# Transformer layer with three-branch attention, pooling branch, feed-forward and final norm

A Trainium2 kernel in Tile, and a series of changes to it. Each change is traced through the code, then its result is given.

The kernel splits each fp32 operand of its large products into a rounded F32R part and a remainder, and `mm3` accumulates three matmuls per term in PSUM. It projects keys, values and queries, runs the pooling branch, then interleaves score, softmax and value steps over query tiles and head pairs, with gate matmuls as filler. The tail merges the branches through `w_out` into the residual `acc`, in two halves of 512 columns, and runs the feed-forward block in eight groups of 512 hidden rows. Sums of squares for the two last norms are gathered by `square_into` in `sqa` and `sq` and reduced on TensorE by `sumsq_r`, whose `bcast` spreads the result over `r2B`. The code states no semaphore wait: waits come, among others, from tile dependencies, from slots, which a tile gives back after its last access, and from memory that tiles of a closed pool held.

## The inputs

The reference program's inputs, by name, type and shape:

~~~text
x: float32 [1, 1024, 1024]
norm_mix: float32 [1, 1024]
w_in: float32 [1, 1024, 3864]
cmp_pe_k: float32 [1, 32, 64]
cmp_pe_v: float32 [1, 32, 64]
cmp_k_w1: float32 [1, 2048, 256]
cmp_k_w2: float32 [1, 256, 64]
cmp_v_w1: float32 [1, 2048, 256]
cmp_v_w2: float32 [1, 256, 64]
w_branch_attn: float32 [1, 512, 1024]
pool_w: float32 [1, 4, 128, 128]
pool_scale: float32 [1, 512]
w_branch_pool: float32 [1, 512, 1024]
w_out: float32 [1, 1024, 1024]
norm_mlp: float32 [1, 1024]
w_ff1: float32 [1, 1024, 4096]
w_ff2: float32 [1, 4096, 1024]
norm_final: float32 [1024]
~~~

## The kernel

This version passes the check below.

~~~python
from contextlib import ExitStack
import numpy as np
import concourse.bass as bass
import concourse.tile as tile
from concourse import mybir
F32 = mybir.dt.float32
F32R = mybir.dt.float32r
BF16 = mybir.dt.bfloat16
AF = mybir.ActivationFunctionType
ALU = mybir.AluOpType
AX = mybir.AxisListType
PSUM = bass.MemoryType.PSUM
DRAM = bass.MemoryType.DRAM
P = 128
S = 1024
D = 1024
NT = S // P
NK = D // P
HALF = 512
NH = 8
DH = 64
NG = 2
NCB = 64
WT = 4
FF = 4096
EPS = 1e-6
NEG = -1e30
C_Q, C_KC, C_VS, C_KW, C_GATE, C_POOL, C_GA, C_GB = 0, 512, 896, 1024, 1280, 1304, 1816, 2840
def build(tc, a, out, dbg=None):
    nc = tc.nc
    dbg = dbg or {}
    SUB, ADD, MUL, MAX = ALU.subtract, ALU.add, ALU.mult, ALU.max
    def f(ap):
        return ap.bitcast(F32)
    def dump(name, ap):
        if name in dbg:
            nc.sync.dma_start(dbg[name], ap)
    root = ExitStack()
    def pool(stack, name, bufs=1, space=None, side=None):
        kw = dict(name=name, bufs=bufs, reuse_waits="tile")
        if space is DRAM:
            kw.pop("reuse_waits")
        if space is not None:
            kw["space"] = space
        if side is not None:
            kw["side"] = side
        return stack.enter_context(tc.tile_pool(**kw))
    def mm3(ps, terms, first=True, last=True):
        n = len(terms)
        for i, (sh, sl, mh, ml) in enumerate(terms):
            nc.tensor.matmul(ps, lhsT=sh, rhs=mh, start=first and i == 0, stop=False)
            nc.tensor.matmul(ps, lhsT=sh, rhs=ml, start=False, stop=False)
            nc.tensor.matmul(ps, lhsT=sl, rhs=mh, start=False, stop=last and i == n - 1)
    def sub(eng, lo, src, hi):
        eng.tensor_tensor(lo, src, f(hi), op=SUB)
    cp = pool(root, "const")
    xgp = pool(root, "xg")
    dram = pool(root, "dram", space=DRAM)
    gmix = cp.tile([P, NK], F32, name="gmix")
    nc.sync.dma_start(gmix, a["norm_mix"])
    XH = [xgp.tile([P, S], F32R, tag=f"xh{k}", name=f"xh{k}") for k in range(NK)]
    XL = [xgp.tile([P, S], F32R, tag=f"xl{k}", name=f"xl{k}") for k in range(NK)]
    ident = cp.tile([P, P], F32, name="ident")
    identb = cp.tile([P, P], BF16, name="identb")
    maskb = cp.tile([P, 2, P], BF16, name="maskb")
    cmpmask = cp.tile([P, NT, NCB], BF16, name="cmpmask")
    cosT = cp.tile([P, NT, 8], F32, name="cosT")
    sinT = cp.tile([P, NT, 8], F32, name="sinT")
    cosC = cp.tile([P, 8], F32, name="cosC")
    sinC = cp.tile([P, 8], F32, name="sinC")
    invcnt = cp.tile([P, 4, 16], F32, name="invcnt")
    vcol = cp.tile([P, 1], F32, name="vcol")
    peT = cp.tile([P, 2, 16], F32, name="peT")
    pscale = cp.tile([P, 4], F32, name="pscale")
    gmlp = cp.tile([P, NK], F32, name="gmlp")
    gfin = cp.tile([P, NK], F32, name="gfin")
    ones = cp.tile([P, P], F32, name="ones")
    ss = cp.tile([P, NT], F32, name="ss")
    rcol = cp.tile([P, NT], F32, name="rcol")
    rhalf = cp.tile([P, NT], F32, name="rhalf")
    req = cp.tile([P, NT], F32, name="req")
    sg = cp.tile([P, NT, 24], F32, name="sg")
    rB = cp.tile([P, S], F32, name="rB")
    def rsqrt(y, src, wk, n):
        ms = wk.tile([P, NT], F32, name="rs_ms", bufs=2)[:, :n]
        sq = wk.tile([P, NT], F32, name="rs_sq", bufs=2)[:, :n]
        y0 = wk.tile([P, NT], F32, name="rs_y", bufs=2)[:, :n]
        t0 = wk.tile([P, NT], F32, name="rs_t", bufs=2)[:, :n]
        nc.vector.tensor_scalar(ms, src, 1.0 / D, EPS, op0=MUL, op1=ADD)
        nc.scalar.activation(sq, ms, AF.Sqrt)
        nc.vector.reciprocal(y0, sq)
        nc.vector.tensor_tensor(t0, y0, y0, op=MUL)
        nc.vector.tensor_tensor(t0, t0, ms, op=MUL)
        nc.vector.tensor_scalar(t0, t0, -0.5, 1.5, op0=MUL, op1=ADD)
        nc.vector.tensor_tensor(y, y0, t0, op=MUL)
    def bcast(dst, col, ps, wk):
        n = col.shape[1]
        dg = wk.tile([P, HALF], F32, name="sq", bufs=1)
        for j in range(n):
            js = slice(j * P, (j + 1) * P)
            nc.vector.tensor_scalar(dg[:, js], ident, col[:, j:j + 1], None, op0=MUL)
            nc.tensor.matmul(ps[:, js], lhsT=ones, rhs=dg[:, js], start=True, stop=True)
        nc.scalar.copy(dst, ps[:, :n * P])
    def rope(eng, v, nh, cos, sin, wk):
        cb = cos[:, None, None, :].to_broadcast([P, nh, 2, 8])
        sb = sin[:, None, :].to_broadcast([P, nh, 8])
        A = wk.tile([P, 8, 2, 8], F32, name="ropeA", bufs=2)[:, :nh]
        B = wk.tile([P, 8, 2, 8], F32, name="ropeB", bufs=2)[:, :nh]
        x = v[:, :, 0:16].rearrange("p h (b e) -> p h b e", b=2)
        eng.tensor_tensor(A, x, cb, op=MUL)
        eng.tensor_tensor(B[:, :, 0], x[:, :, 1], sb, op=MUL)
        eng.tensor_tensor(B[:, :, 1], x[:, :, 0], sb, op=MUL)
        eng.tensor_tensor(x[:, :, 0], A[:, :, 0], B[:, :, 0], op=SUB)
        eng.tensor_tensor(x[:, :, 1], A[:, :, 1], B[:, :, 1], op=ADD)
    def cols(w, c0, n, k0=0, nk=NK):
        return w[k0 * P:(k0 + nk) * P, c0:c0 + n].rearrange("(k p) c -> p k c", p=P)
    strm = pool(root, "strm")
    def load(src, lo_eng=None, blk=None):
        _, na, n = src.shape
        raw = strm.tile([P, 1024], F32, tag="wraw", name="wraw", bufs=2)
        if blk is None:
            hi = strm.tile([P, 1024], F32R, tag="whi", name="whi", bufs=2)
            lo = strm.tile([P, 1024], F32R, tag="wlo", name="wlo", bufs=2)
        else:
            hi = blk.tile([P, 560], F32R, tag="bhi", name="bhi", bufs=5)
            lo = blk.tile([P, 560], F32R, tag="blo", name="blo", bufs=5)
        v, h, l = raw[:, :na * n], hi[:, :na * n], lo[:, :na * n]
        nc.sync.dma_start(v.rearrange("p (a n) -> p a n", a=na), src)
        nc.scalar.copy(h, v)
        sub(lo_eng or nc.gpsimd, l, v, h)
        return h.rearrange("p (a n) -> p a n", a=na), l.rearrange("p (a n) -> p a n", a=na)
    attn = ExitStack()
    vk = pool(attn, "vk")
    vst = [vk.tile([P, NT, NG, P], F32R, name=f"vst{b}") for b in range(2)]
    vch = vk.tile([DH, NG, P], F32R, name="vch")
    kds = vk.tile([P, NG, NCB + S], F32R, name="kds")
    kdw = vk.tile([P, NG, S], F32R, name="kdw")
    qd = [dram.tile([P, 2 * NH * DH], F32, name=f"qd{t}") for t in range(NT)]
    gbd = [[dram.tile([P, HALF], F32, name=f"gbd{m}_{h}") for h in range(2)] for m in range(NK)]
    tad = [[dram.tile([P, HALF], F32, name=f"tad{m}_{h}") for h in range(2)] for m in range(NK)]
    kvctx = ExitStack()
    kvp = pool(kvctx, "kv", side="right")
    kvA = kvp.tile([P, NT, 512], F32, name="kvA")
    blkctx = ExitStack()
    blk = pool(blkctx, "blk")
    with ExitStack() as st:
        pa = pool(st, "pa")
        ps0 = pool(st, "ps0", bufs=8, space=PSUM)
        acc = [ps0.tile([P, HALF], F32, name="acc0") for _ in range(NT)]
        for k in range(NK):
            xr = pa.tile([P, S], F32, name="xr", bufs=3)
            wr = pa.tile([P, HALF], F32, name="wr", bufs=2)
            wh = pa.tile([P, HALF], F32R, name="wh", bufs=3)
            wl = pa.tile([P, HALF], F32R, name="wl", bufs=3)
            nc.sync.dma_start(wr, a["w_in"][k * P:(k + 1) * P, C_KC:C_KC + HALF])
            nc.sync.dma_start(xr, a["xT"][k * P:(k + 1) * P, :])
            nc.scalar.copy(wh, wr)
            sub(nc.gpsimd, wl, wr, wh)
            for h in range(2):
                sl = slice(h * HALF, (h + 1) * HALF)
                nc.vector.tensor_scalar(XH[k][:, sl], xr[:, sl], gmix[:, k:k + 1], None, op0=MUL)
                nc.vector.scalar_tensor_tensor(XL[k][:, sl], xr[:, sl], gmix[:, k:k + 1], f(XH[k][:, sl]),
                                               op0=MUL, op1=SUB)
            for t in range(NT):
                sl = slice(t * P, (t + 1) * P)
                mm3(acc[t], [(XH[k][:, sl], XL[k][:, sl], wh, wl)], first=k == 0, last=k == NK - 1)
            if k == 0:
                for t_, n_ in ((ident, "ident"), (identb, "identb"), (maskb, "maskb"), (cmpmask, "cmpmask"),
                               (cosT, "cosT"), (sinT, "sinT"), (cosC, "cosC"), (sinC, "sinC"),
                               (invcnt, "invcnt"), (vcol, "vcol"), (peT, "peT"), (pscale, "pool_scale"),
                               (gmlp, "norm_mlp"), (gfin, "norm_final")):
                    nc.sync.dma_start(t_, a[n_])
                nc.gpsimd.memset(ones, 1.0)
            xt = pa.tile([P, D], F32, name="xt", bufs=2)
            nc.sync.dma_start(xt, a["x"][k * P:(k + 1) * P, :])
            nc.scalar.activation(xt, xt, AF.Square, accum_out=ss[:, k:k + 1])
        rsqrt(rcol, ss, pa, NT)
        nc.vector.tensor_scalar(rhalf, rcol, 0.5, None, op0=MUL)
        nc.vector.tensor_scalar(req, rcol, 0.125, None, op0=MUL)
        for t in range(NT):
            rc = rcol[:, t:t + 1]
            nc.scalar.activation(kvA[:, t, 0:384], acc[t][:, 0:384], AF.Copy, scale=rc)
            vv = acc[t][:, 384:512].rearrange("p (g d) -> p g d", g=NG)
            nc.vector.tensor_scalar(vst[0][:, t, :, 0:DH], vv, rc, None, op0=MUL)
            nc.vector.scalar_tensor_tensor(vst[0][:, t, :, DH:P], vv, rc, f(vst[0][:, t, :, 0:DH]),
                                           op0=MUL, op1=SUB)
    psTctx = ExitStack()
    psT = pool(psTctx, "psT", bufs=2, space=PSUM)
    def dup(ap):
        n = ap.shape[1]
        return ap[:, :, None, :].to_broadcast([P, n, 2, DH])
    with ExitStack() as st:
        psF = pool(st, "psF", bufs=4, space=PSUM)
        psH = pool(st, "psH", bufs=2, space=PSUM)
        wkA = pool(st, "wkA", side="right")
        def compress(kv):
            X = wkA.tile([P, 16, NG, NCB], F32, name="X")
            Xh = wkA.tile([P, 16, NG, NCB], F32R, name="Xh")
            Xl = wkA.tile([P, 16, NG, NCB], F32R, name="Xl")
            nc.gpsimd.memset(X[DH:P, :, :, NCB - 1:NCB], 0.0)
            for t4 in range(NT // 4):
                ps = psT.tile([P, HALF], F32, name="psT")
                for j in range(4):
                    nc.tensor.transpose(ps[:, j * P:(j + 1) * P], kvA[:, 4 * t4 + j, kv * P:(kv + 1) * P], ident)
                for jj in range(2):
                    rows = slice(jj * DH, (jj + 1) * DH)
                    c0 = 32 * t4 - jj
                    lo = 1 if c0 < 0 else 0
                    for g in range(NG):
                        src = ps[g * DH:(g + 1) * DH].rearrange("p (b l) -> p l b", l=16)[:, :, lo:]
                        dst = X[rows, :, g, c0 + lo:c0 + 32]
                        pe = peT[rows, kv][:, :, None].to_broadcast([DH, 16, 32 - lo])
                        nc.vector.tensor_tensor(dst, src, pe, op=ADD)
            hid = psH.tile([P, HALF], F32, name="psH")[:, :256]
            w1 = a["cmp_k_w1" if kv == 0 else "cmp_v_w1"]
            for c in range(4):
                cs = slice(4 * c, 4 * c + 4)
                nc.scalar.copy(Xh[:, cs], X[:, cs])
                sub(nc.vector, Xl[:, cs], X[:, cs], Xh[:, cs])
                wh, wl = load(w1[:, cs, :], nc.vector if c % 2 else nc.gpsimd)
                mm3(hid, [(Xh[:, 4 * c + l].rearrange("p g b -> p (g b)"),
                           Xl[:, 4 * c + l].rearrange("p g b -> p (g b)"), wh[:, l], wl[:, l])
                          for l in range(4)], first=c == 0, last=c == 3)
            w2 = wkA.tile([P, 2, DH], F32, name="w2", bufs=1)
            w2h = wkA.tile([P, 2, DH], F32R, name="w2h", bufs=1)
            w2l = wkA.tile([P, 2, DH], F32R, name="w2l", bufs=1)
            nc.sync.dma_start(w2, cols(a["cmp_k_w2" if kv == 0 else "cmp_v_w2"], 0, DH, 0, 2))
            nc.scalar.copy(w2h, w2)
            sub(nc.gpsimd, w2l, w2, w2h)
            g1 = wkA.tile([P, 256], F32, name="g1", bufs=1)
            g2 = wkA.tile([P, 256], F32, name="g2", bufs=1)
            nc.scalar.activation(g1, hid, AF.Square)
            nc.vector.tensor_scalar(g1, g1, 0.044715, 1.0, op0=MUL, op1=ADD)
            nc.vector.tensor_tensor(g1, g1, hid, op=MUL)
            nc.scalar.activation(g2, g1, AF.Tanh, scale=0.7978845608028654)
            nc.vector.scalar_tensor_tensor(g1, g2, 1.0, hid, op0=ADD, op1=MUL)
            hps = psH.tile([P, HALF], F32, name="psH")[:, :256].rearrange("p (c r) -> p c r", c=2)
            for c in range(2):
                nc.tensor.transpose(hps[:, c], g1[:, c * P:(c + 1) * P], ident)
            hh = wkA.tile([P, 2, P], F32R, name="hh", bufs=1)
            hl = wkA.tile([P, 2, P], F32R, name="hl", bufs=1)
            nc.scalar.copy(hh, hps)
            nc.vector.tensor_tensor(hl, hps, f(hh), op=SUB)
            cps = psH.tile([P, HALF], F32, name="psH")[:, :DH]
            mm3(cps, [(hh[:, c], hl[:, c], w2h[:, c], w2l[:, c]) for c in range(2)])
            if kv == 0:
                kc = wkA.tile([P, 2, DH], F32, name="kc", bufs=1)
                for e in range(2):
                    nc.scalar.activation(kc[:, e], cps, AF.Copy, scale=0.5)
                rope(nc.vector, kc, 2, cosC, sinC, wkA)
                dump("kcmp", kc[:, 0])
                tp = psH.tile([P, HALF], F32, name="psH")[:, :P]
                nc.tensor.transpose(tp, kc.rearrange("p e d -> p (e d)"), ident)
                tp = tp.rearrange("p (g b) -> p g b", g=NG)
                kh = kds[:, :, 0:NCB]
                nc.scalar.copy(kh, tp)
                nc.vector.tensor_tensor(kh[DH:P], tp[DH:P], f(kh[DH:P]), op=SUB)
            else:
                vc = wkA.tile([P, DH], F32, name="vc", bufs=1)
                vh = wkA.tile([P, P], F32R, name="vh", bufs=1)
                nc.scalar.activation(vc, cps, AF.Copy, scale=0.5)
                dump("vcmp", vc)
                nc.scalar.copy(vh[:, 0:DH], vc)
                sub(nc.vector, vh[:, DH:P], vc, vh[:, 0:DH])
                for g in range(NG):
                    nc.vector.tensor_copy(vch[:, g], f(vh[g * DH:(g + 1) * DH]))
        def keys(t, br, dst):
            c0 = 256 + 128 * br
            ps = psT.tile([P, HALF], F32, name="psT")[:, :P]
            rope(nc.vector, kvA[:, t, c0:c0 + 128].rearrange("p (h d) -> p h d", d=DH), NG, cosT[:, t], sinT[:, t], wkA)
            nc.tensor.transpose(ps, kvA[:, t, c0:c0 + P], ident)
            for g in range(NG):
                src = ps[g * DH:(g + 1) * DH]
                nc.scalar.copy(dst[0:DH, g], src)
                nc.vector.tensor_tensor(dst[DH:P, g], src, f(dst[0:DH, g]), op=SUB)
        def block_w(c0, n):
            return [load(cols(a["w_in"], c0, n, 2 * c, 2), nc.vector, blk) for c in range(4)]
        def block2(w):
            for t in range(NT):
                sl = slice(t * P, (t + 1) * P)
                ps = psF.tile([P, HALF], F32, name="psF")
                mm3(ps[:, :280], [(XH[k][:, sl], XL[k][:, sl], w[k // 2][0][:, k % 2], w[k // 2][1][:, k % 2])
                                  for k in range(NK)])
                rc = rcol[:, t:t + 1]
                nc.scalar.activation(kvA[:, t, 384:512], ps[:, 0:128], AF.Copy, scale=rc)
                vv = ps[:, 128:256].rearrange("p (g d) -> p g d", g=NG)
                nc.vector.tensor_scalar(vst[1][:, t, :, 0:DH], vv, rc, None, op0=MUL)
                nc.vector.scalar_tensor_tensor(vst[1][:, t, :, DH:P], vv, rc, f(vst[1][:, t, :, 0:DH]),
                                               op0=MUL, op1=SUB)
                nc.scalar.activation(sg[:, t], ps[:, 256:280], AF.Tanh, scale=rhalf[:, t:t + 1])
                keys(t, 1, kdw[:, :, t * P:(t + 1) * P])
            nc.vector.tensor_scalar(sg, sg, 0.5, 0.5, op0=MUL, op1=ADD)
        def qblock(b):
            w = block_w(b * 256, 256)
            for t in range(NT):
                sl = slice(t * P, (t + 1) * P)
                ps = psF.tile([P, HALF], F32, name="psF")
                mm3(ps[:, :256], [(XH[k][:, sl], XL[k][:, sl], w[k // 2][0][:, k % 2], w[k // 2][1][:, k % 2])
                                  for k in range(NK)])
                q = wkA.tile([P, 4, 2, DH], F32, name="q", bufs=2)
                nc.scalar.activation(q, dup(ps[:, :256].rearrange("p (h d) -> p h d", d=DH)), AF.Copy,
                                     scale=req[:, t:t + 1])
                rope(nc.gpsimd, q.rearrange("p h e d -> p (h e) d"), 8, cosT[:, t], sinT[:, t], wkA)
                nc.sync.dma_start(qd[t][:, b * 512:(b + 1) * 512], q.rearrange("p h e d -> p (h e d)"))
                if b == 0:
                    keys(t, 0, kds[:, :, NCB + t * P:NCB + (t + 1) * P])
                elif t in (2, 5):
                    hf = t // 3
                    bcast(rB[:, hf * HALF:(hf + 1) * HALF], rcol[:, 4 * hf:4 * hf + 4],
                          psH.tile([P, HALF], F32, name="psH"), wkA)
        w2b = block_w(C_KW, 280)
        compress(0)
        compress(1)
        block2(w2b)
        qblock(0)
        qblock(1)
        dump("kds", f(kds))
        dump("kdw", f(kdw))
        dump("vst0", f(vst[0]))
        dump("vst1", f(vst[1]))
        dump("sg", sg)
        dump("rB", rB)
    kvctx.close()
    blkctx.close()
    with ExitStack() as st:
        psF = pool(st, "psF2", bufs=4, space=PSUM)
        wb = pool(st, "wb")
        mxh = wb.tile([P, 4, S], F32R, name="mxh")
        mxl = wb.tile([P, 4, S], F32R, name="mxl")
        pwh = wb.tile([P, 4, P], F32R, name="pwh")
        pwl = wb.tile([P, 4, P], F32R, name="pwl")
        with ExitStack() as st2:
            wu = pool(st2, "wu")
            PADS = 16
            pwr = wu.tile([P, PADS + S], F32, name="s", bufs=3)[:, :4 * P].rearrange("p (g d) -> p g d", g=4)
            nc.sync.dma_start(pwr, a["pool_w"].rearrange("g c d -> c g d"))
            nc.scalar.copy(pwh, pwr)
            sub(nc.gpsimd, pwl, pwr, pwh)
            def pool_in(m):
                wh, wl = load(cols(a["w_in"], C_POOL + m * P, P))
                u = wu.tile([P, PADS + S], F32, name="u", bufs=2)
                nc.gpsimd.memset(u[:, :PADS], 0.0)
                for hf in range(2):
                    sl = slice(hf * HALF, (hf + 1) * HALF)
                    ps = psF.tile([P, HALF], F32, name="psF")
                    mm3(ps, [(wh[:, k], wl[:, k], XH[k][:, sl], XL[k][:, sl]) for k in range(NK)])
                    nc.vector.tensor_tensor(u[:, PADS + hf * HALF:PADS + (hf + 1) * HALF], ps, rB[:, sl], op=MUL)
                w = 2 << m
                cur, sh = u, 1
                while sh < w:
                    nxt = wu.tile([P, PADS + S], F32, name="s", bufs=3)
                    b0 = 2 * sh if 2 * sh < PADS else PADS
                    nc.vector.tensor_tensor(nxt[:, b0:], cur[:, b0:], cur[:, b0 - sh:PADS + S - sh], op=ADD)
                    cur, sh = nxt, 2 * sh
                pl = wu.tile([P, PADS + S], F32, name="s", bufs=3)[:, :S]
                p16 = wu.tile([P, 16], F32, name="p16", bufs=1)
                nc.vector.scalar_tensor_tensor(pl[:, 16:], cur[:, PADS + 16:], 1.0 / w, u[:, PADS + 16:],
                                               op0=MUL, op1=SUB)
                nc.vector.tensor_tensor(p16, cur[:, PADS:PADS + 16], invcnt[:, m], op=MUL)
                nc.vector.tensor_tensor(pl[:, :16], p16, u[:, PADS:PADS + 16], op=SUB)
                plh = wu.tile([P, S], F32R, name="plh", bufs=1)
                pll = wu.tile([P, S], F32R, name="pll", bufs=1)
                nc.scalar.copy(plh, pl)
                sub(nc.vector, pll, pl, plh)
                return m, plh, pll
            def pool_mix(m, plh, pll):
                for hf in range(2):
                    sl = slice(hf * HALF, (hf + 1) * HALF)
                    ps = psF.tile([P, HALF], F32, name="psF")
                    mm3(ps, [(pwh[:, m], pwl[:, m], plh[:, sl], pll[:, sl])])
                    nc.scalar.activation(mxh[:, m, sl], ps, AF.Copy, scale=pscale[:, m:m + 1])
                    nc.vector.scalar_tensor_tensor(mxl[:, m, sl], ps, pscale[:, m:m + 1], f(mxh[:, m, sl]),
                                                   op0=MUL, op1=SUB)
            wg = pool(st2, "wg", side="right")
            prev = None
            for m in (3, 2, 1, 0):
                cur = pool_in(m)
                if prev is not None:
                    pool_mix(*prev)
                prev = cur
            for m in range(NK):
                gh, gl = load(cols(a["w_in"], C_GB + m * P, P))
                bh, bl = load(cols(a["w_branch_pool"], m * P, P, 0, 4))
                zz = []
                for hf in range(2):
                    sl = slice(hf * HALF, (hf + 1) * HALF)
                    ps = psF.tile([P, HALF], F32, name="psF")
                    mm3(ps, [(gh[:, k], gl[:, k], XH[k][:, sl], XL[k][:, sl]) for k in range(NK)])
                    z = wg.tile([P, HALF], F32, name="z", bufs=3)
                    nc.vector.tensor_tensor(z, ps, rB[:, sl], op=MUL)
                    nc.scalar.activation(z, z, AF.Tanh, scale=0.5)
                    zz.append(z)
                if m == 0:
                    pool_mix(*prev)
                for hf in range(2):
                    sl = slice(hf * HALF, (hf + 1) * HALF)
                    ps = psF.tile([P, HALF], F32, name="psF")
                    mm3(ps, [(bh[:, k], bl[:, k], mxh[:, k, sl], mxl[:, k, sl]) for k in range(4)])
                    gb = wg.tile([P, HALF], F32, name="gb", bufs=2)
                    nc.vector.scalar_tensor_tensor(gb, zz[hf], 1.0, ps, op0=ADD, op1=MUL)
                    nc.sync.dma_start(gbd[m][hf], gb)
    octx = ExitStack()
    op = pool(octx, "o", side="right")
    oT = op.tile([P, 4, S], F32, name="oT")
    with ExitStack() as st:
        wk = pool(st, "wkB")
        psS = pool(st, "psS", bufs=2, space=PSUM)
        psO = pool(st, "psO", bufs=1, space=PSUM)
        oacc = psO.tile([P, 2, 2, P], F32, name="oacc")
        psG = pool(st, "psG", bufs=1, space=PSUM)
        def ga_terms():
            for m in range(NK):
                gh, gl = load(cols(a["w_in"], C_GA + m * P, P))
                for hf in range(2):
                    sl = slice(hf * HALF, (hf + 1) * HALF)
                    ps = psG.tile([P, HALF], F32, name="psG")
                    for k in range(NK):
                        mm3(ps, [(gh[:, k], gl[:, k], XH[k][:, sl], XL[k][:, sl])], k == 0, k == NK - 1)
                        if k < NK - 1:
                            yield
                    z = wk.tile([P, HALF], F32, name="z", bufs=2)
                    nc.vector.tensor_tensor(z, ps, rB[:, sl], op=MUL)
                    nc.scalar.activation(z, z, AF.Tanh, scale=0.5)
                    nc.sync.dma_start(tad[m][hf], z)
                    yield
        def load_q(i, g):
            qi = wk.tile([P, HALF], F32, name="qi", bufs=2)
            nc.sync.dma_start(qi, qd[i][:, g * HALF:(g + 1) * HALF])
            return qi
        def split_q(qi):
            ps = psT.tile([P, HALF], F32, name="psT").rearrange("p (h n) -> p h n", h=4)
            for h in range(4):
                nc.tensor.transpose(ps[:, h], qi[:, h * P:(h + 1) * P], ident)
            qh = wk.tile([P, 4, P], F32R, name="qh", bufs=2)
            ql = wk.tile([P, 4, P], F32R, name="ql", bufs=2)
            nc.scalar.copy(qh, ps)
            nc.vector.tensor_tensor(ql, ps, f(qh), op=SUB)
            return qh, ql
        def scores(ps, q, kd, masks):
            nc.tensor.matmul(ps, lhsT=q[0], rhs=kd, start=True, stop=False)
            nc.tensor.matmul(ps, lhsT=q[1], rhs=kd, start=False, stop=not masks)
            for n, (c, w, m) in enumerate(masks):
                nc.tensor.matmul(ps[:, c:c + w], lhsT=identb, rhs=m, start=False, stop=n == len(masks) - 1)
        diag, far = maskb[:, 0], maskb[:, 1]
        def softmax_part(u, e, j, v, p):
            nm, sm = u["nm"][:, e, j:j + 1], u["sm"][:, e, j:j + 1]
            flat = len(v.shape) == 2
            nc.vector.tensor_reduce(nm, v, axis=AX.X if flat else AX.XY, op=MAX, negate=True)
            nc.scalar.activation(p if flat else p.rearrange("p (a n) -> p a n", a=2), v, AF.Exp, bias=nm, accum_out=sm)
        def unit_sel(u, e):
            i, g = u["i"], u["g"]
            ns = (i + 1) * P
            ks, cm, q = kds[:, g, :], cmpmask[:, i], u["q"][e]
            s = psS.tile([P, 2, HALF], F32, name="psS")
            pS = wk.tile([P, NCB + S], F32, name="pS", bufs=4)
            u["pS"].append(pS)
            hs = ns // 2
            if i == NT - 1:
                scores(s[:, 0, :], q, ks[:, NCB:NCB + hs], [])
                scores(s[:, 1, :], q, ks[:, NCB + hs:NCB + ns], [(hs - P, P, diag)])
                sv = s
            elif NCB + ns <= HALF:
                scores(s[:, 0, :NCB + ns], q, ks[:, :NCB + ns], [(0, NCB, cm), (NCB + ns - P, P, diag)])
                sv = s[:, 0, NCB:NCB + ns]
            else:
                scores(s[:, 0, :NCB + hs], q, ks[:, :NCB + hs], [(0, NCB, cm)])
                scores(s[:, 1, NCB:NCB + hs], q, ks[:, NCB + hs:NCB + ns], [(hs - P, P, diag)])
                sv = s[:, :, NCB:NCB + hs]
            softmax_part(u, e, 1, sv, pS[:, NCB:NCB + ns])
            if i < NT - 1:
                softmax_part(u, e, 0, s[:, 0, 0:NCB], pS[:, :NCB])
        def unit_win(u, e):
            i, g = u["i"], u["g"]
            nw = u["nw"]
            kw, q = kdw[:, g, u["w0"] * P:(i + 1) * P], u["q"][e]
            w = psS.tile([P, 2, HALF], F32, name="psS")
            pW = wk.tile([P, 5 * P], F32, name="pW", bufs=4)
            u["pW"].append(pW)
            hw = nw // 2
            if nw < HALF:
                wv = w[:, 0, :nw]
                scores(wv, q, kw, [(nw - P, P, diag)])
            else:
                scores(w[:, 0, :hw], q, kw[:, :hw], [(0, P, far)] if i >= WT else [])
                if i == NT - 1:
                    scores(w[:, 0, HALF - NCB:], q, kds[:, g, 0:NCB], [(0, NCB, cmpmask[:, i])])
                scores(w[:, 1, :hw], q, kw[:, hw:], [(hw - P, P, diag)])
                wv = w[:, :, :hw]
            softmax_part(u, e, 2, wv, pW[:, :nw])
            if i == NT - 1:
                softmax_part(u, e, 0, w[:, 0, HALF - NCB:], u["pS"][e][:, :NCB])
            if e == 1:
                ns = (i + 1) * P
                h0 = 2 * u["hp"]
                c = u["cc"]
                nc.vector.tensor_scalar(c, u["sm"], 1e-30, None, op0=MAX)
                nc.vector.reciprocal(c, c)
                nc.vector.tensor_tensor(c, c, sg[:, i].rearrange("p (b h) -> p h b", b=3)[:, h0:h0 + 2], op=MUL)
                if i == 0:
                    nc.vector.tensor_scalar(c[:, :, 0], c[:, :, 0], vcol, None, op0=MUL)
                for e_ in range(2):
                    pS, pW = u["pS"][e_], u["pW"][e_]
                    nc.vector.tensor_scalar(pS[:, NCB:NCB + ns], pS[:, NCB:NCB + ns], c[:, e_, 1:2], None, op0=MUL)
                    nc.vector.tensor_scalar(pS[:, :NCB], pS[:, :NCB], c[:, e_, 0:1], None, op0=MUL)
                    nc.gpsimd.tensor_tensor(pW[:, :nw], pW[:, :nw], c[:, e_, 2:3].to_broadcast([P, nw]), op=MUL)
        def units_a(i, hp, q):
            w0 = max(0, i - WT)
            u = dict(i=i, hp=hp, g=hp // 2, w0=w0, nw=(i + 1 - w0) * P, pS=[], pW=[],
                     q=[(q[0][:, 2 * (hp % 2) + e], q[1][:, 2 * (hp % 2) + e]) for e in range(2)])
            for n in ("nm", "sm", "cc"):
                u[n] = wk.tile([P, 2, 3], F32, name=n, bufs=3)
            return u, [lambda e=e, fn=fn: fn(u, e) for e in range(2) for fn in (unit_sel, unit_win)]
        ngrp = [0]
        def units_b(u):
            i, hp, g, nw, w0 = (u[n] for n in ("i", "hp", "g", "nw", "w0"))
            blocks = [(u["pS"], NCB + b * P, vst[0][:, b, g], P) for b in range(i + 1)]
            blocks += [(u["pW"], b * P, vst[1][:, w0 + b, g], P) for b in range(nw // P)]
            blocks.append((u["pS"], 0, vch[:, g], NCB))
            o = oacc[:, hp % 2]
            nb = len(blocks)
            groups = [blocks[b0:b0 + 2] for b0 in range(0, nb, 2)]
            parts = {}
            def tr(gi):
                bl = groups[gi]
                n = len(bl)
                ps = psT.tile([P, HALF], F32, name="psT").rearrange("p (b e n) -> p b e n", b=2, e=2)
                for j, (src, c0, _, _) in enumerate(bl):
                    for e in range(2):
                        nc.tensor.transpose(ps[:, j, e], src[e][:, c0:c0 + P], ident)
                ph = wk.tile([P, 2, 2, P], F32R, name="ph", bufs=3)
                pl = wk.tile([P, 2, 2, P], F32R, name="pl", bufs=3)
                nc.scalar.copy(ph[:, :n], ps[:, :n])
                ngrp[0] += 1
                nc.vector.tensor_tensor(pl[:, :n], ps[:, :n], f(ph[:, :n]), op=SUB)
                parts[gi] = (ph, pl)
            def pv(gi):
                ph, pl = parts.pop(gi)
                for j, (_, _, v, rows) in enumerate(groups[gi]):
                    b = 2 * gi + j
                    nc.tensor.matmul(o, lhsT=v, rhs=ph[:rows, j], start=b == 0, stop=False)
                    nc.tensor.matmul(o, lhsT=v, rhs=pl[:rows, j], start=False, stop=b == nb - 1)
                if gi == len(groups) - 1:
                    ot = wk.tile([P, 2, P], F32, name="ot", bufs=2)
                    nc.scalar.copy(ot[DH:P], o[DH:P])
                    for e in range(2):
                        nc.vector.tensor_tensor(oT[e * DH:(e + 1) * DH, hp, i * P:(i + 1) * P], o[0:DH, e],
                                                ot[DH:P, e], op=ADD)
            seq = []
            for gi in range(len(groups)):
                seq.append(lambda gi=gi: tr(gi))
                if gi >= LAG:
                    seq.append(lambda gi=gi: pv(gi - LAG))
            for gi in range(max(0, len(groups) - LAG), len(groups)):
                seq.append(lambda gi=gi: pv(gi))
            return seq
        LAG = 1
        fill = ga_terms()
        pairs = [(i, hp) for i in range(NT) for hp in range(NH // 2)]
        weight = [min(i + 1, 5) + i + 2 for i, _ in pairs]
        total, nterm = sum(weight), 2 * NK * NK
        done, given = 0.0, 0
        def advance(w):
            nonlocal done, given
            done += w
            while given < nterm and given < nterm * done / total:
                next(fill, None)
                given += 1
        qi = load_q(0, 0)
        q = split_q(qi)
        qnext = load_q(0, 1)
        bseq, bw = [], 0
        for n in range(len(pairs) + 1):
            aseq = []
            if n < len(pairs):
                i, hp = pairs[n]
                u, aseq = units_a(i, hp, q)
                if hp % 2:
                    def nxt(j=2 * i + hp // 2 + 1):
                        nonlocal q, qnext
                        if j < 2 * NT:
                            q = split_q(qnext)
                            if j + 1 < 2 * NT:
                                qnext = load_q((j + 1) // 2, (j + 1) % 2)
                    aseq.append(nxt)
            na, nb = len(aseq), len(bseq)
            tot = na + nb
            ia = 0
            for ib in range(nb + 1):
                want = na if ib == nb else (ib * na) // nb + 1 if nb else na
                while ia < min(want, na):
                    aseq[ia]()
                    advance(bw / tot)
                    ia += 1
                if ib < nb:
                    bseq[ib]()
                    advance(bw / tot)
            if n < len(pairs):
                bseq, bw = units_b(u), weight[n]
        for _ in fill:
            pass
        dump("oT", oT)
    psTctx.close()
    attn.close()
    accp = pool(root, "acc")
    acc = accp.tile([P, NK, S], F32, name="accx")
    r2B = rB
    HH = [xgp.tile([P, S], F32R, tag=f"xh{k}", name=f"hh{k}") for k in range(NK)]
    HL = [xgp.tile([P, S], F32R, tag=f"xl{k}", name=f"hl{k}") for k in range(NK)]
    def sumsq_r(sqs, wk, psp, dst):
        ps = psp.tile([P, HALF], F32, name=PSN[id(psp)])
        n = sqs[0].shape[1] // P
        for j in range(n):
            for e, sq in enumerate(sqs):
                nc.tensor.matmul(ps[:, 2 * j:2 * j + 1], lhsT=sq[:, j * P:(j + 1) * P], rhs=ones[:, 0:1],
                                 start=e == 0, stop=e == len(sqs) - 1)
        col = wk.tile([P, NT], F32, name="rs_c", bufs=2)[:, :n]
        rsqrt(col, ps[:, 0:2 * n:2], wk, n)
        ps2 = psp.tile([P, HALF], F32, name=PSN[id(psp)])
        bcast(dst, col, ps2, wk)
    def square_into(sqs, src, m, wk, sqa, last=None):
        n = src.shape[1]
        if m == 0:
            nc.scalar.activation(sqa[:, :n], src, AF.Square)
            sqs.append(sqa[:, :n])
        else:
            if m == NK - 1 and last is not None:
                sq = last.tile([P, HALF], F32, name="t0", bufs=2)[:, :n]
            else:
                sq = wk.tile([P, HALF], F32, name="sq", bufs=1)[:, :n]
            nc.scalar.activation(sq, src, AF.Square)
            if m == NK - 1:
                sqs.append(sq)
            else:
                nc.gpsimd.tensor_tensor(sqa[:, :n], sqa[:, :n], sq, op=ADD)
    psM = pool(root, "psM", bufs=4, space=PSUM)
    psY = pool(root, "psY", bufs=4, space=PSUM)
    PSN = {id(psM): "psm", id(psY): "psy"}
    with ExitStack() as st:
        wm = pool(st, "wm")
        for hf in range(2):
            sl = slice(hf * HALF, (hf + 1) * HALF)
            oh = wm.tile([P, 4, HALF], F32R, name="oh")
            ol = wm.tile([P, 4, HALF], F32R, name="ol")
            for c in range(4):
                nc.scalar.copy(oh[:, c], oT[:, c, sl])
                sub(nc.vector, ol[:, c], oT[:, c, sl], oh[:, c])
            mg = []
            for m in range(NK):
                wh, wl = load(cols(a["w_branch_attn"], m * P, P, 0, 4), nc.vector if m % 2 else nc.gpsimd)
                ps = psM.tile([P, HALF], F32, name="psm")
                mm3(ps, [(wh[:, k], wl[:, k], oh[:, k], ol[:, k]) for k in range(4)])
                ta = wm.tile([P, HALF], F32, name="ta", bufs=2)
                gb = wm.tile([P, HALF], F32, name="gb", bufs=1)
                nc.sync.dma_start(ta, tad[m][hf])
                nc.sync.dma_start(gb, gbd[m][hf])
                nc.vector.scalar_tensor_tensor(ta, ta, 1.0, ps, op0=ADD, op1=MUL)
                nc.vector.tensor_tensor(ta, ta, gb, op=ADD)
                mh = wm.tile([P, HALF], F32R, name=f"mh{m}")
                ml = wm.tile([P, HALF], F32R, name=f"ml{m}")
                nc.scalar.copy(mh, ta)
                sub(nc.vector, ml, ta, mh)
                mg.append((mh, ml))
            if hf == 1:
                sumsq_r(sqs, wm, psY, r2B[:, :HALF])
            sqa = accp.tile([P, HALF], F32, name="sqa", bufs=2)
            sqs = []
            for m in range(NK):
                wh, wl = load(cols(a["w_out"], m * P, P), nc.vector if m % 2 else nc.gpsimd)
                nc.sync.dma_start(acc[:, m, sl], a["xT"][m * P:(m + 1) * P, sl])
                ps = psM.tile([P, HALF], F32, name="psm")
                mm3(ps, [(wh[:, k], wl[:, k], mg[k][0], mg[k][1]) for k in range(NK)])
                nc.vector.scalar_tensor_tensor(acc[:, m, sl], ps, 0.5, acc[:, m, sl], op0=MUL, op1=ADD)
                nc.vector.tensor_scalar(HH[m][:, sl], acc[:, m, sl], gmlp[:, m:m + 1], None, op0=MUL)
                nc.vector.scalar_tensor_tensor(HL[m][:, sl], acc[:, m, sl], gmlp[:, m:m + 1], f(HH[m][:, sl]),
                                               op0=MUL, op1=SUB)
                square_into(sqs, acc[:, m, sl], m, accp, sqa)
        dump("x2", acc)
    octx.close()
    with ExitStack() as st:
        wf = pool(st, "wf")
        def load_rows(src, q):
            raw = strm.tile([P, 1024], F32, tag="wraw", name="wraw", bufs=2)
            hi = wf.tile([P, 1024], F32R, name=f"w2h{q}")
            lo = wf.tile([P, 1024], F32R, name=f"w2l{q}")
            nc.sync.dma_start(raw, src)
            nc.scalar.copy(hi, raw)
            sub(nc.gpsimd, lo, raw, hi)
            return hi, lo
        def finish(sl, sqs):
            sumsq_r(sqs, accp, psY, r2B[:, sl])
            for m in range(NK):
                nc.vector.scalar_tensor_tensor(acc[:, m, sl], acc[:, m, sl], gfin[:, m:m + 1], r2B[:, sl],
                                               op0=MUL, op1=MUL)
                nc.sync.dma_start(out[m * P:(m + 1) * P, sl], acc[:, m, sl])
        NGRP = FF // P // 4
        for j in range(NGRP):
            fh, fl = [], []
            for q in range(4):
                ht = 4 * j + q
                wh, wl = load(cols(a["w_ff1"], ht * P, P))
                fhq = wf.tile([P, S], F32R, name=f"fh{q}")
                flq = wf.tile([P, S], F32R, name=f"fl{q}")
                for hf in range(2):
                    sl = slice(hf * HALF, (hf + 1) * HALF)
                    ps = psY.tile([P, HALF], F32, name="psy")
                    mm3(ps, [(wh[:, k], wl[:, k], HH[k][:, sl], HL[k][:, sl]) for k in range(NK)])
                    if ht == 0 and hf == 0:
                        sumsq_r(sqs, accp, psM, r2B[:, HALF:])
                    t0 = wf.tile([P, HALF], F32, name="t0", bufs=2)
                    nc.vector.scalar_tensor_tensor(t0, ps, 0.0, r2B[:, sl], op0=MAX, op1=MUL)
                    nc.scalar.activation(t0, t0, AF.Square)
                    nc.scalar.copy(fhq[:, sl], t0)
                    sub(nc.vector, flq[:, sl], t0, fhq[:, sl])
                fh.append(fhq)
                fl.append(flq)
            w2 = [load_rows(a["w_ff2"][(4 * j + q) * P:(4 * j + q + 1) * P, :], q) for q in range(4)]
            last = j == NGRP - 1
            segs = [(0, 512), (512, 256), (768, 256)] if last else [(0, 512), (512, 512)]
            pend = None
            for c0, n in segs:
                sl = slice(c0, c0 + n)
                if last:
                    sqs, sqa = [], accp.tile([P, HALF], F32, name="sqa", bufs=2)
                for m in range(NK):
                    ms = slice(m * P, (m + 1) * P)
                    ps = psM.tile([P, HALF], F32, name="psm")[:, :n]
                    mm3(ps, [(w2[q][0][:, ms], w2[q][1][:, ms], fh[q][:, sl], fl[q][:, sl]) for q in range(4)])
                    nc.vector.tensor_tensor(acc[:, m, sl], ps, acc[:, m, sl], op=ADD)
                    if last:
                        square_into(sqs, acc[:, m, sl], m, accp, sqa, wf)
                    if pend and m == 1:
                        finish(*pend)
                pend = (sl, sqs) if last else None
        finish(*pend)
    root.close()
def layouts(inputs):
    import ml_dtypes
    g = {k: np.asarray(v) for k, v in inputs.items()}
    c = np.ascontiguousarray
    x = g["x"][0]
    col = lambda v: c(v.reshape(-1, P).T)
    w1 = lambda v: c(v[0].reshape(2, 16, DH, 256).transpose(0, 2, 1, 3).reshape(P, 16, 256))
    pe = [g[n][0].reshape(2, 16, DH).transpose(0, 2, 1).reshape(P, 16) for n in ("cmp_pe_k", "cmp_pe_v")]
    ar = {
        "x": c(x), "xT": c(x.T), "norm_mix": col(g["norm_mix"][0]), "norm_mlp": col(g["norm_mlp"][0]),
        "norm_final": col(g["norm_final"]), "pool_scale": col(g["pool_scale"][0]), "w_in": c(g["w_in"][0]),
        "cmp_k_w1": w1(g["cmp_k_w1"]), "cmp_v_w1": w1(g["cmp_v_w1"]), "cmp_k_w2": c(g["cmp_k_w2"][0]),
        "cmp_v_w2": c(g["cmp_v_w2"][0]), "peT": c(np.stack(pe, 1)), "pool_w": c(g["pool_w"][0]),
        "w_branch_attn": c(g["w_branch_attn"][0]), "w_branch_pool": c(g["w_branch_pool"][0]),
        "w_out": c(g["w_out"][0]), "w_ff1": c(g["w_ff1"][0]), "w_ff2": c(g["w_ff2"][0]),
    }
    f4, bf = np.float32, ml_dtypes.bfloat16
    n = np.arange(P)
    inv = (500000.0 ** (-np.arange(0, 16, 2, dtype=np.float64) / 16)).astype(f4)
    ang = np.arange(S, dtype=f4)[:, None] * inv
    angc = (np.arange(NCB, dtype=f4) * 16 + 31)[:, None] * inv
    tok = lambda v: c(v.reshape(NT, P, 8).transpose(1, 0, 2))
    ar["cosT"], ar["sinT"] = tok(np.cos(ang)), tok(np.sin(ang))
    ar["cosC"], ar["sinC"] = c(np.tile(np.cos(angc), (2, 1))), c(np.tile(np.sin(angc), (2, 1)))
    ar["ident"] = np.eye(P, dtype=f4)
    ar["identb"] = np.eye(P, dtype=f4).astype(bf)
    k, q = n[None, :], n[:, None]
    ar["maskb"] = c(np.stack([np.where(k > q, NEG, 0.0), np.where(k <= q, NEG, 0.0)], 1).astype(bf))
    t = np.arange(NT)[None, :, None] * P + n[:, None, None]
    ar["cmpmask"] = np.where(16 * np.arange(NCB)[None, None, :] + 31 > t, NEG, 0.0).astype(bf)
    cnt = np.stack([1.0 / np.minimum(np.arange(16) + 1, w) for w in (2, 4, 8, 16)]).astype(f4)
    ar["invcnt"] = c(np.broadcast_to(cnt, (P, 4, 16)))
    ar["vcol"] = (n >= 31).astype(f4)[:, None]
    return ar
def kernel(**inputs):
    import concourse.bacc as bacc
    from concourse.bass_utils import run_bass_kernel_spmd
    nc = bacc.Bacc("TRN2", target_bir_lowering=False, num_devices=1)
    arrays, aps = {}, {}
    for name, v in layouts(inputs).items():
        arrays[f"in_{name}"] = v
        aps[name] = nc.dram_tensor(f"in_{name}", v.shape, mybir.dt.from_np(v.dtype), kind="ExternalInput").ap()
    out = nc.dram_tensor("outT", (D, S), F32, kind="ExternalOutput").ap()
    with tile.TileContext(nc) as tc:
        build(tc, aps, out)
    r = run_bass_kernel_spmd(nc, [arrays], core_ids=[0])
    return np.ascontiguousarray(r.results[0]["outT"].T)[None]
~~~

## The check

Each version is built for the chip and then run in the instruction-level simulator with its race detector on. The run must end, and the outputs must be finite and agree with the reference within bounds. A version can fail by a data race (a PSUM bank conflict among them), a semaphore race, a deadlock, NaN or inf, wrong values, a read of memory that it has not written, or a refusal by the build. The simulator fills memory that was never written with NaN and refuses most reads of bytes that still belong to an earlier tile. Tile gives a tile its slot at its first write; tiles of one tag take their slots in the order in which the code first writes them, while other ready work may be reordered; a deadlock over slots is found when the kernel is built.

## Change 1, to the kernel above

~~~diff
--- before.py
+++ after.py
@@ -617,16 +617,13 @@
         rsqrt(col, ps[:, 0:2 * n:2], wk, n)
         ps2 = psp.tile([P, HALF], F32, name=PSN[id(psp)])
         bcast(dst, col, ps2, wk)
-    def square_into(sqs, src, m, wk, sqa, last=None):
+    def square_into(sqs, src, m, wk, sqa):
         n = src.shape[1]
         if m == 0:
             nc.scalar.activation(sqa[:, :n], src, AF.Square)
             sqs.append(sqa[:, :n])
         else:
-            if m == NK - 1 and last is not None:
-                sq = last.tile([P, HALF], F32, name="t0", bufs=2)[:, :n]
-            else:
-                sq = wk.tile([P, HALF], F32, name="sq", bufs=1)[:, :n]
+            sq = wk.tile([P, HALF], F32, name="sq", bufs=1)[:, :n]
             nc.scalar.activation(sq, src, AF.Square)
             if m == NK - 1:
                 sqs.append(sq)
@@ -662,7 +659,7 @@
                 mg.append((mh, ml))
             if hf == 1:
                 sumsq_r(sqs, wm, psY, r2B[:, :HALF])
-            sqa = accp.tile([P, HALF], F32, name="sqa", bufs=2)
+            sqa = accp.tile([P, HALF], F32, name="sqa", bufs=1)
             sqs = []
             for m in range(NK):
                 wh, wl = load(cols(a["w_out"], m * P, P), nc.vector if m % 2 else nc.gpsimd)
@@ -719,15 +716,14 @@
             pend = None
             for c0, n in segs:
                 sl = slice(c0, c0 + n)
-                if last:
-                    sqs, sqa = [], accp.tile([P, HALF], F32, name="sqa", bufs=2)
+                sqs = []
                 for m in range(NK):
                     ms = slice(m * P, (m + 1) * P)
                     ps = psM.tile([P, HALF], F32, name="psm")[:, :n]
                     mm3(ps, [(w2[q][0][:, ms], w2[q][1][:, ms], fh[q][:, sl], fl[q][:, sl]) for q in range(4)])
                     nc.vector.tensor_tensor(acc[:, m, sl], ps, acc[:, m, sl], op=ADD)
                     if last:
-                        square_into(sqs, acc[:, m, sl], m, accp, sqa, wf)
+                        square_into(sqs, acc[:, m, sl], m, accp, sqa)
                     if pend and m == 1:
                         finish(*pend)
                 pend = (sl, sqs) if last else None
~~~

The change drops the `last` argument of `square_into`, takes every `sq` from its `wk` pool, allocates `sqa` only in the `w_out` loop with `bufs=1`, and resets `sqs` for every segment. Two things are to be checked: whether `sumsq_r` at `ht == 0` still receives the `sqs` of the second half, and whether `sqa` still holds a segment's sums when `finish(*pend)` reads them.

`sqs = []` stands in `for c0, n in segs:`, which follows the `for q in range(4):` loop of its group. At `j == 0` the call `sumsq_r(sqs, accp, psM, r2B[:, HALF:])` comes before any reset, so it receives the second half's list.

In the last group all segments write one `sqa` tile. Segment 0 leaves in `pend` `sqa[:, :512]` and the `sq` of `m == 7`, which holds the only `sq` slot of `accp`. Segment 1 overwrites `sqa[:, :256]` at `m == 0`, so sums that `finish` needs are lost. That fault shows only in values; the schedule is built first.

At `m == 1` ScalarE's square needs the `sq` slot, which frees once the matmuls of `finish` have read the old `sq`. For the first 128 columns that matmul, `e == 1`, accumulates onto the one with `e == 0`, which reads `sqa[:, 0:128]` and so follows GpSimd's `m == 1` addition into `sqa`. The addition reads the new `sq`, whose square has no slot. The circle is closed.

Verdict: it deadlocks.

Result: the version deadlocked.

~~~text
DeadlockException: Deadlock detected!
Tile sq_12892 (needed by I-12893, InstActivation from kernel.py::627) is waiting for a slot of tag 'sq' (without tag= or offset=, a tile's tag is its name) of pool 'acc' (bufs=1); all of that tag's slots are held by sq_12861.
If the tiles on a line above must be live at the same time, raise bufs= for their tag or give some of them another tag.
  line 775, in kernel: with tile.TileContext(nc) as tc:
~~~

## Change 2, to the kernel above

~~~diff
--- before.py
+++ after.py
@@ -623,10 +623,7 @@
             nc.scalar.activation(sqa[:, :n], src, AF.Square)
             sqs.append(sqa[:, :n])
         else:
-            if m == NK - 1 and last is not None:
-                sq = last.tile([P, HALF], F32, name="t0", bufs=2)[:, :n]
-            else:
-                sq = wk.tile([P, HALF], F32, name="sq", bufs=1)[:, :n]
+            sq = wk.tile([P, HALF], F32, name="sq", bufs=1)[:, :n]
             nc.scalar.activation(sq, src, AF.Square)
             if m == NK - 1:
                 sqs.append(sq)
~~~

The change makes `square_into` take `sq` from `wk` with `bufs=1` for every `m` above 0, leaving its `last` argument unused. Two things are to be checked: whether the `sq` kept in `pend` can be read by `finish` and released so that the next segment's first `sq` gets the slot, and whether `dg` in `bcast`, which shares that tag in `accp`, gets its slot in turn.

The tag `sq` has one slot in `accp`. Segment 0's `sq` of `m == 7` sits in `pend`, and segment 1's square at `m == 1` stands in the code before `finish(*pend)`, so it waits for that slot. The `e == 1` matmuls of `sumsq_r` free it. Besides that `sq` they need segment 0's `sqa`, a `psY` slot and `ones`. Segment 1 writes the other of the two `sqa` slots, so no input depends on the waiting square. TensorE runs these matmuls while ScalarE waits, and the slot passes on.

The new `sq` is read only by GpSimd's addition into segment 1's `sqa`, and is then released. Next under the tag comes `dg`: VectorE fills it from `col`, and four matmuls read it into `ps2`. `col` comes from sums already formed, and the `sq` of `m == 2` follows `dg`, so `dg` waits for nothing behind it. Segment 2 reuses the `sqa` slot that segment 0's `finish` has freed and passes the `sq` slot along the same chain. Every wait ends, and each sum is read intact.

Verdict: it passes the check.

Result: the version passed the check.

## Change 3, to the kernel above

~~~diff
--- before.py
+++ after.py
@@ -651,6 +651,7 @@
                 mm3(ps, [(wh[:, k], wl[:, k], oh[:, k], ol[:, k]) for k in range(4)])
                 ta = wm.tile([P, HALF], F32, name="ta", bufs=2)
                 gb = wm.tile([P, HALF], F32, name="gb", bufs=1)
+                nc.sync.dma_start(acc[:, m, sl], a["xT"][m * P:(m + 1) * P, sl])
                 nc.sync.dma_start(ta, tad[m][hf])
                 nc.sync.dma_start(gb, gbd[m][hf])
                 nc.vector.scalar_tensor_tensor(ta, ta, 1.0, ps, op0=ADD, op1=MUL)
~~~

The change adds a DMA of the `xT` block into `acc[:, m, sl]` in the `w_branch_attn` loop and leaves the same DMA in the `w_out` loop. Two things are to be checked: whether the memory given to `acc` has no pending accesses by earlier tiles when the added DMA writes it, and whether both DMAs land before the in-place `scalar_tensor_tensor` adds to `acc[:, m, sl]`.

`acc` is the only tile of its tag in `accp`, a pool opened after `attn.close()`, and `pool` passes `reuse_waits="tile"`. The added DMA is now the first write of `acc`, so it carries the wait for earlier tiles in that memory, such as those of `vk`. Their accessors are the score and value matmuls and other work traced above, and none of it reads `acc`. The wait points only backward, so it ends and the write meets no pending access.

For each `m` and `hf` both DMAs copy the same block of the input `xT` into `acc[:, m, sl]`. The Trainium skill, "DMA: Bandwidth & Descriptors", says a shared queue does not order two writes; only the completion semaphore does. Here the overlap of the two destinations makes the second wait for the first, and `scalar_tensor_tensor` reads `acc[:, m, sl]` after the second. No instruction touches the block between the two DMAs, and `hf == 1` writes columns 512 to 1023, apart from the first half. `0.5 * ps` is added once, onto `xT`.

Verdict: it passes the check.

Result: the version passed the check.

## Change 4, to the kernel above

~~~diff
--- before.py
+++ after.py
@@ -727,7 +727,7 @@
                     mm3(ps, [(w2[q][0][:, ms], w2[q][1][:, ms], fh[q][:, sl], fl[q][:, sl]) for q in range(4)])
                     nc.vector.tensor_tensor(acc[:, m, sl], ps, acc[:, m, sl], op=ADD)
                     if last:
-                        square_into(sqs, acc[:, m, sl], m, accp, sqa, wf)
+                        square_into(sqs, acc[:, m, sl], m, accp, sqa)
                     if pend and m == 1:
                         finish(*pend)
                 pend = (sl, sqs) if last else None
~~~

The change omits `wf` from the `square_into` call of the last feed-forward group, so the `sq` of `m == NK - 1` comes from `accp` instead of the `t0` tag. Two things are to be checked: whether `finish(*pend)` can read that `sq` and free its single slot for the next segment's `sq`, and whether `dg` in `bcast`, under the same tag, gets the slot in turn.

Without the sixth argument `last` is `None`, so at `m == 7` segment 0 takes `sq` from `accp`, where the tag has one slot, and `pend` keeps it. In segment 1, `square_into` at `m == 0` writes only `sqa`, in the other of its two slots. The square of `m == 1` asks for the `sq` slot, and `finish(*pend)` follows that `square_into` call. Its eight `sumsq_r` matmuls read segment 0's `sqa` and `sq` into a `psY` tile. All of these are complete without the pending square, so TensorE goes ahead, the old `sq` is released and ScalarE gets the slot.

Under the tag the order is then: this `sq`, `dg`, the `sq` of `m == 2`. The first is freed by GpSimd's addition into segment 1's `sqa`. `dg` is filled by VectorE from `col`, whose `rsqrt` tiles have tags of their own, and freed by four matmuls into `ps2`; only then is the slot needed for `m == 2`. Segment 2 hands the slot on likewise with two column blocks, and the last `finish` has no later `sq` behind it. No chain returns to its start.

Verdict: it passes the check.

Result: the version passed the check.
